# A change to a kernel

A Trainium2 kernel in Tile. Each change is traced through the code before it is run; then its result is given, and at the end why.

## The inputs

From the reference program:

~~~python
D_MODEL = 1024
BATCH = 1
SEQ = 256
DEPTH = 2
GRID_W = 64
CTX_LEN = 256
EPS = 1e-6
N_MOD = 6
F_GROUPS = 4
F_GROUP_DIM = 64
F_WIDTH = F_GROUPS * F_GROUP_DIM
NA_HEADS = 8
NA_HEAD_DIM = 64
NA_WIDTH = NA_HEADS * NA_HEAD_DIM
WIN_H = 8
WIN_W = 16
Q_BLOCK = 16
KEY_SPAN = Q_BLOCK + WIN_W
CONV_GROUPS = 4
CONV_GROUP_DIM = 64
CONV_WIDTH = CONV_GROUPS * CONV_GROUP_DIM
CONV_K = 3
N_BRANCH = 3
Q_OFF = F_WIDTH
K_OFF = Q_OFF + NA_WIDTH
V_OFF = K_OFF + NA_WIDTH
U_OFF = V_OFF + NA_WIDTH
B_OFF = U_OFF + CONV_WIDTH
C_OFF = B_OFF + CONV_WIDTH
G_OFF = C_OFF + CONV_WIDTH
PROJ_WIDTH = G_OFF + N_BRANCH * D_MODEL
SPLITS = (Q_OFF, K_OFF, V_OFF, U_OFF, B_OFF, C_OFF, G_OFF)
D_FF = 2816
N_EXPERTS = 8
TOP_K = 2
D_FF_EXPERT = 3584
N_DENSE = (DEPTH + 1) // 2
N_MOE = DEPTH // 2
kernel_name = "hybrid_fnet_natten_shortconv_moe_dit"
_drawn_inputs = setup_inputs
def setup_inputs(seed: int = 0) -> dict:
    key = jax.random.key(seed)
    ks = jax.random.split(key, 24)
    f32 = jnp.float32
    D = D_MODEL
    def nrm(k, shape, scale):
        return jax.random.normal(k, shape, f32) * scale
    return {
        "x": nrm(ks[0], (BATCH, SEQ, D), 1.0),
        "c": nrm(ks[1], (BATCH, D), 1.0),
        "ctx": nrm(ks[2], (BATCH, CTX_LEN, D), 1.0),
        "c_ctx": nrm(ks[3], (D,), 1.0),
        "norm1_g": 1.0 + nrm(ks[4], (DEPTH, D), 0.1),
        "norm2_g": 1.0 + nrm(ks[5], (DEPTH, D), 0.1),
        "w_ada": nrm(ks[6], (DEPTH, D, N_MOD * D), 0.5 * D ** -0.5),
        "b_ada": nrm(ks[7], (DEPTH, N_MOD * D), 0.01),
        "w_in": nrm(ks[8], (DEPTH, D, PROJ_WIDTH), D ** -0.5),
        "conv_w": nrm(ks[9], (DEPTH, CONV_K, CONV_WIDTH), CONV_K ** -0.5),
        "na_rpb": nrm(ks[10], (DEPTH, NA_HEADS, 2 * WIN_H - 1, 2 * WIN_W - 1), 0.1),
        "w_fourier": nrm(ks[11], (DEPTH, F_WIDTH, D), F_WIDTH ** -0.5),
        "w_na": nrm(ks[12], (DEPTH, NA_WIDTH, D), NA_WIDTH ** -0.5),
        "w_conv_out": nrm(ks[13], (DEPTH, CONV_WIDTH, D), CONV_WIDTH ** -0.5),
        "w_out": nrm(ks[14], (DEPTH, D, D), D ** -0.5),
        "ffn_w_gate": nrm(ks[15], (N_DENSE, D, D_FF), D ** -0.5),
        "ffn_w_up": nrm(ks[16], (N_DENSE, D, D_FF), D ** -0.5),
        "ffn_w_down": nrm(ks[17], (N_DENSE, D_FF, D), D_FF ** -0.5),
        "moe_router": nrm(ks[18], (N_MOE, D, N_EXPERTS), D ** -0.5),
        "moe_w_gate": nrm(ks[19], (N_MOE, N_EXPERTS, D, D_FF_EXPERT), D ** -0.5),
        "moe_w_up": nrm(ks[20], (N_MOE, N_EXPERTS, D, D_FF_EXPERT), D ** -0.5),
        "moe_w_down": nrm(ks[21], (N_MOE, N_EXPERTS, D_FF_EXPERT, D), D_FF_EXPERT ** -0.5),
        "final_g": 1.0 + nrm(ks[22], (D,), 0.1),
    }
def setup_inputs(seed=0):
    import zlib
    import numpy as np
    out = dict(_drawn_inputs(seed))
    spreads = {}
    factors = {}
    for name, (base, spread) in spreads.items():
        noise = np.random.default_rng([zlib.crc32(name.encode()), seed]).standard_normal(out[name].shape)
        drawn = base * np.exp(spread * noise) if base else spread * noise
        out[name] = jnp.asarray(drawn.astype(out[name].dtype))
    for name, factor in factors.items():
        out[name] = (out[name] * factor).astype(out[name].dtype)
    return out
~~~

## The kernel

This version passes the check below. Parts that the changes do not touch are left out, as marked.

~~~python
from contextlib import ExitStack
import numpy as np
import concourse.bass as bass
import concourse.tile as tile
from concourse import mybir
F32 = mybir.dt.float32
F32R = mybir.dt.float32r
I32 = mybir.dt.int32
U32 = mybir.dt.uint32
AF = mybir.ActivationFunctionType
ALU = mybir.AluOpType
AX = mybir.AxisListType
PE, ACT, DVE = mybir.EngineType.PE, mybir.EngineType.Activation, mybir.EngineType.DVE
TAIL = (PE, ACT)
CHAIN = {PE, DVE}
P = 128
D = 1024
KD = 8
S = 256
T = 512
L = 2
GW = 64
EPS = 1e-6
FF = 22
FF_GROUPS = ((0, 8), (8, 8), (16, 6))
NE = 8
FE = 7
NEG = -1e30
RING = 12
SCRATCH = 2048
HALVES = 5
SIDE = (0, 2, 2, 2, 2, 2, 3, 3)
SPLITS = (6, 9, 11, 13, 14, 14, 16, 16)
LAG = ((), (), (0, 1), (2,), (3, 4), (5,), (6,), (7,))
START = (("a0", 0), ("a0", 1), ("v", 0), ("a0", 2), ("a0", 3), ("qk", 2), ("a0", 4), ("a0", 5), ("v", 1), ("a0", 6), ("a0", 7), ("qk", 3))
DENSE = (("q1 k1", "f0", "f1", "A0 A1", "q2", "k2", "u0", "u1", "q3", "k3", "B0 B1", "c0", "c1", "b0", "b1", "", ""),
         ("f0", "f1 u0", "u1 q2", "k2", "A0 q3", "k3", "B0 c0", "c1 b0", "b1"))
EARLY = (("cc", (KD, 2)), ("sel2", (2,)), ("g1", (L, KD)), ("bada", (L, 48)), ("ident", (P,)))
LATER = (("g2", (L, KD)), ("gf", (KD,)), ("convw", (L, 2, 3)), ("tri", (P,)), ("iot", (P,)),
         ("router", (KD, 32)), ("sel8", (NE,)))
FOURIER = (("cd", (S,)), ("cl", (2, S)), ("nsl", (2, S)))
class Stream:
    def __init__(self, net, plan, ahead, parts, aside=0):
        self.aside = aside
        self.net, self.plan, self.ahead, self.parts = net, plan, ahead, parts
        self.units = [(i, j) for i, (_, _, nu, _, _) in enumerate(plan) for j in range(nu)]
        self.loaded, self.raws, self.halves = 0, {}, 0
        self.at, self.made, self.count, self.ready = 0, 0, 0, {}
        self.alive, self.kept, self.used = [], {}, []
        self.hold = len(self.units)
    def load(self, upto):
        nc = self.net.nc
        while self.loaded < min(upto, len(self.plan)):
            _, src, _, n, pool = self.plan[self.loaded]
            if pool is None:
                if self.halves == HALVES:
                    return
                self.halves += 1
            eng = nc.gpsimd if self.loaded < self.aside else nc.sync
            if pool is None:
                t = self.net.halves()
                for j in range(2):
                    eng.dma_start(t[j], src[:, j * D:(j + 1) * D])
            else:
                t = pool.tile([P, 2048], F32, tag="raw", name="raw")
# ... lines 66 to 68 left out
    def upto(self, n=None):
        self.hold = len(self.units) if n is None else n
        self.make()
    def make(self):
        net = self.net
        while self.made < self.hold:
            i, j = self.units[self.made]
            key, _, nu, n, _ = self.plan[i]
            whole = key[0] in ("a0", "at")
            if not whole and len(self.alive) == len(self.parts) or self.made > self.at + 8:
                return
            self.load(i + self.ahead)
            if i not in self.raws:
                return
            raw = self.raws[i]
            if whole:
                self.ready[self.made] = raw
            else:
                m = n // nu
                wh, wl = self.parts[self.count % len(self.parts)]
                h = wh.tile([P, 1024], F32R, tag="wh", name="wh")
                lo = wl.tile([P, 1024], F32R, tag="wl", name="wl")
                net.split(h[:, :m], lo[:, :m], raw[:, j * m:(j + 1) * m])
                self.ready[self.made] = (h, lo)
                self.alive.append(self.made)
                self.count += 1
            if j == nu - 1:
                del self.raws[i]
            self.made += 1
    def next(self, *key, keep=False):
        i, _ = self.units[self.at]
        assert self.plan[i][0] == key, (self.plan[i][0], key)
        self.free()
        u = self.ready.pop(self.at)
        self.halves -= self.plan[i][4] is None
        if keep:
            self.kept[id(u)] = self.at
        else:
            self.used = [self.at]
        self.at += 1
        return u
    def free(self, *units):
        for x in self.used + [self.kept.pop(id(u)) for u in units]:
            if x in self.alive:
                self.alive.remove(x)
        self.used = []
        self.make()
class Net:
    def __init__(self, nc, tc, es, a):
        self.nc, self.tc, self.a = nc, tc, a
        pool = lambda name, bufs=1, **kw: es.enter_context(tc.tile_pool(name=name, bufs=bufs, **kw))
        self.cst = pool("cst")
        self.wraw = pool("wraw", 3)
        self.wh = pool("wh", 4)
        self.wl = pool("wl", 4)
        self.ps = pool("ps", 8, space=bass.MemoryType.PSUM)
        self.tmp = pool("tmp", 2)
    def bank(self):
        return self.ps.tile([P, 512], F32, tag="ps", name="ps")
    def t2(self, dt=F32):
        return self.tmp.tile([P, T], dt, tag="t2", name="t2", bufs=5)
    def act(self, out, x, func, **kw):
        self.last = self.nc.scalar.activation(out, x, func, **kw).ins
    def after_last(self, inst):
        self.tc.add_manual_dep(inst.ins, self.last.name,
                               mybir.DependencyInfo(mybir.DependencyClass.NoSync, mybir.DependencyReason.DATA),
                               reason="table")
    def table(self, func):
        self.after_last(self.nc.scalar.preload_act_table(func))
    def split(self, h, lo, src):
        self.nc.scalar.copy(h, src)
        self.nc.vector.tensor_sub(lo, src, h.bitcast(F32))
    def mm3(self, ps, wh, wl, xh, xl, start, stop):
        nc = self.nc
        nc.tensor.matmul(ps, wh, xh, start=start, stop=False)
        nc.tensor.matmul(ps, wh, xl, start=False, stop=False)
        nc.tensor.matmul(ps, wl, xh, start=False, stop=stop)
    def unit_mm(self, todo, x, n0, n1, k0=0, nk=KD, ks=None):
        xh, xl = x
        for k in range(nk) if ks is None else ks:
            c = slice((k0 + k) * P, (k0 + k + 1) * P)
            for ps, (h, lo) in todo:
                self.mm3(ps[:, n0:n1], h[:, c], lo[:, c], xh(k)[:, n0:n1], xl(k)[:, n0:n1], k == 0, k == nk - 1)
def pairs(pool, n, name, dt, w=T, bufs=None):
    ts = [pool.tile([P, 2, w], dt, tag=f"w{w}", name=f"{name}{i}", bufs=bufs) for i in range((n + 1) // 2)]
    return lambda k: ts[k // 2][:, k % 2]
def side(l):
    if l == 0:
        blocks = iter(range(16, 48, 2))
        return [[(next(blocks), 2) for _ in range(n)] for n in SIDE]
    return [[(2 * i, 2 if i < 8 else 1)] for i in range(24)]
def make_plan(a, net):
    plan = []
    add = lambda key, src, nu=2, n=2048: plan.append((key, src, nu, n, None if key[0] == "a0" else net.wraw))
    def mixing(l, side):
        w = a["w_in"][l]
        if l == 0:
            for n, i in START:
                if n == "a0":
                    add((n, i), a["w_a0"][i], 1)
                else:
                    add((n, l), w[i])
        else:
            for n, i in (("qk", 2), ("qk", 3), ("v", 0), ("v", 1)):
                add((n, l), w[i])
        order = (("f", 6), ("qk", 4), ("u", 7), ("qk", 5), ("c", 9), ("b", 8))
        for i in (0, 1, 2, 3, 4, 5) if l == 0 else (0, 2, 1, 3, 4, 5):
            n, j = order[i]
            add((n, l), w[j])
        for m in range(KD):
            add(("gb", l), a["w_gb"][l, 2 * m])
            add(("gb", l), a["w_gb"][l, 2 * m + 1])
            for b, _ in side[m] if side else ():
                add(("at", l, b), a["w_at"][l, b // 2], 1)
        for g in range(4):
            add(("out", l), a["w_out"][l, g])
    mixing(0, side(0))
    side1 = side(1)
    for f0, nf in FF_GROUPS:
        for f in range(f0, f0 + nf):
            add(("gu",), a["w_gu"][f])
            for m, _ in side1[f]:
                add(("at", 1, m), a["w_at"][1, m // 2], 1)
        for g in range(4):
            n = 2 * nf * P
            add(("dn",), a["w_dn"][g, :, f0 * P * 2:f0 * P * 2 + n], 2, n)
            if f0 + nf == FF:
                for m, _ in side1[FF + g] if g < 2 else ():
                    add(("at", 1, m), a["w_at"][1, m // 2], 1)
    mixing(1, [])
    return plan
def expert_plan(a, pools):
    plan, n = [], 0
    steps = [(e, f) for e in range(NE) for f in range(FE)]
    for i in range(len(steps) + 1):
        srcs = []
        if i < len(steps):
            e, f = steps[i]
            srcs += [(("g", e, f), a["moe_g"][e, f, hf]) for hf in range(2)]
            srcs += [(("u", e, f), a["moe_u"][e, f, hf]) for hf in range(2)]
        if i > 0:
            e, f = steps[i - 1]
            srcs += [(("d", e, f), a["moe_d"][e, f, hf]) for hf in range(2)]
        for key, src in srcs:
            plan.append((key, src, 2, 2048, pools[n % len(pools)]))
            n += 1
    return plan
def build(nc, tc, a, out):
    with ExitStack() as es:
        net = Net(nc, tc, es, a)
        cst, tmp = net.cst, net.tmp
        st = Stream(net, make_plan(a, net), 3, [(net.wh, net.wl)] * 4)
        def packed(name, parts, pool, eng):
            sizes = [int(np.prod(sh)) for _, sh in parts]
            t = pool.tile([P, sum(sizes)], F32, name=name)
            eng.dma_start(t, a[name])
            views, o = [], 0
            for (_, sh), n in zip(parts, sizes):
# ... lines 227 to 229 left out
                if len(sh) == 3:
                    v = v.rearrange("p (a b c) -> p a b c", a=sh[0], b=sh[1])
                views.append(v)
                o += n
            return views
        cc, sel2, g1, bada, ident = packed("early", EARLY, cst, nc.scalar)
        first = ExitStack()
        ctx = first.enter_context(tc.tile_pool(name="ctx", bufs=1, reuse_waits="tile"))
        res = [p.tile([P, KD, S], F32, name=f"res{s}") for s, p in enumerate((cst, ctx))]
        def load_x(s):
            for k in range(0, KD, 4):
                nc.sync.dma_start(res[s][:, k:k + 4], a["xT"][:, s, k:k + 4])
        ones = cst.tile([P, P], F32, name="ones")
        nc.vector.memset(ones, 1.0)
        eps = cst.tile([P, 1], F32, name="eps")
        nc.vector.memset(eps, EPS)
        cs = ctx.tile([P, KD, 32], F32, name="cs")
        nc.vector.memset(cs, 0.0)
        net.act(cs[:, :, 0:2], cc, AF.Silu)
        net.table(AF.Sqrt)
        mods = [cst.tile([P, 48, 2], F32, name=f"mod{l}") for l in range(L)]
        sc0 = cst.tile([P, KD, 2], F32, name="sc0")
        def mod_first(k):
            w = st.next("a0", k)
            pm = net.bank()
            for kk in range(KD):
                q = kk % 4
                nc.tensor.matmul(pm[32 * q:32 * q + 32, :S], cs[:, kk, :], w[kk // 4][:, q * S:(q + 1) * S],
                                 start=kk < 4, stop=kk >= 4)
            row = net.t2()
            nc.scalar.copy(row[:, :S], pm[:, :S])
            return pm, row
        def mod_first_end(k, pm, row):
            pt = pm[:, S:S + 4].rearrange("p (a b) -> p a b", a=2)
            for j in range(2):
                nc.tensor.matmul(pt[:, j], row[:, j * P:(j + 1) * P], sel2, start=True, stop=True)
            nc.vector.tensor_tensor(mods[0][:, k:k + KD + 1:KD], pt,
                                    bada[:, 0, k:k + KD + 1:KD, None].to_broadcast([P, 2, 2]), op=ALU.add)
            nc.vector.scalar_tensor_tensor(sc0[:, k], mods[0][:, KD + k], 1.0,
                                           g1[:, 0, k:k + 1].to_broadcast([P, 2]), op0=ALU.add, op1=ALU.mult)
        def mod_blocks(l, m, ns, csb, junk):
            w = st.next("at", l, m)
            for j in range(2):
                for s in range(ns):
                    nc.vector.tensor_tensor_reduce(junk, w[:, j * D:(j + 1) * D], csb[s], 1.0,
                                                   bada[:, l, m + j:m + j + 1], ALU.mult, ALU.add,
                                                   mods[l][:, m + j, s:s + 1])
        def scales(l, which, g, ns=2):
            t = cst.tile([P, KD, 2], F32, name=f"sc{l}{which}")
            nc.vector.scalar_tensor_tensor(
                t[:, :, :ns], mods[l][:, (3 * which + 1) * KD:(3 * which + 2) * KD, :ns], 1.0,
                g[:, l, :, None].to_broadcast([P, KD, ns]), op0=ALU.add, op1=ALU.mult)
            return t
        acc = cst.tile([P, T], F32, name="acc")
        LAT, CTX, ALL = (0, S), (S, T), (0, T)
        lastsq = {}
        def square(k, cols):
            c = slice(*cols)
            sq = net.t2() if k else acc
            for c0 in range(cols[0], cols[1], S):
                nc.scalar.activation(sq[:, c0:c0 + S], res[c0 // S][:, k], AF.Square)
                lastsq[c0, c0 + S] = sq
            if 0 < k < KD - 1:
                nc.vector.tensor_add(acc[:, c], acc[:, c], sq[:, c])
        def rms(cols):
            pm = net.bank()
            n = (cols[1] - cols[0]) // P
            for t in range(n):
                c0 = cols[0] + t * P
                for x in (acc, lastsq[c0 // S * S, c0 // S * S + S]):
                    nc.tensor.matmul(pm[:, t:t + 1], x[:, c0:c0 + P], ones[:, 0:1], start=x is acc, stop=x is not acc)
            return root(pm[:, 0:n])
        def root(sums):
            rt = tmp.tile([P, 4], F32, tag="rt", name="rt", bufs=2)[:, :sums.shape[-1]]
            net.act(rt, sums, AF.Sqrt, bias=eps, scale=1.0 / D)
            nc.vector.reciprocal(rt, rt)
            return rt
        def spread(rt):
            n = rt.shape[-1]
            pm = net.bank()
            for t in range(n):
                nc.tensor.matmul(pm[:, t * P:(t + 1) * P], rt[:, t:t + 1].to_broadcast([P, P]), ident,
                                 start=True, stop=True)
            return pm[:, :n * P]
        R = {}
        def rstd(cols):
            R[cols[0]] = spread(rms(cols))
        def norm_chunk(l, which, sc, hx, k, *parts):
            t = net.t2()
            todo = [(cols[0] // S, slice(*cols), *(x(k)[:, cols[0]:cols[1]] for x in hx),
                     mods[l][:, 3 * which * KD + k, cols[0] // S:cols[0] // S + 1]) for cols in parts]
            with tc.high_priority() if k < 3 and LAT in parts else ExitStack():
                for s, c, _, _, _ in todo:
                    nc.vector.scalar_tensor_tensor(t[:, c], res[s][:, k], sc[:, k, s:s + 1], R[s * S],
                                                   op0=ALU.mult, op1=ALU.mult)
                for _, c, hh, _, sh in todo:
                    net.act(hh, t[:, c], AF.Identity, bias=sh)
                for _, c, hh, hl, sh in todo:
                    nc.vector.scalar_tensor_tensor(hl, t[:, c], sh, hh.bitcast(F32), op0=ALU.add, op1=ALU.subtract)
        def gated_add(l, which, m, pm, cols):
            for s in range(cols[0] // S, cols[1] // S):
                c = slice(s * S, s * S + S)
                nc.vector.scalar_tensor_tensor(
                    res[s][:, m], pm[:, c], mods[l][:, (3 * which + 2) * KD + m, s:s + 1], res[s][:, m],
                    op0=ALU.mult, op1=ALU.add)
        def project_out(l, which, unit, x, nk, m, cols, last, between=None):
            pm = net.bank()
            half = nk // 2
            net.unit_mm([(pm, unit)], x, cols[0], cols[1], 0, nk, range(half))
            if between:
                between()
            net.unit_mm([(pm, unit)], x, cols[0], cols[1], 0, nk, range(half, nk))
            gated_add(l, which, m, pm, cols)
            if last:
                square(m, cols)
        def into_norm(l, which, key, x, nk, m0):
            us = [st.next(*key, keep=True) for _ in range(2)]
            for j in range(2):
                project_out(l, which, us[j], x, nk, m0 + j, LAT, True)
            project_out(l, which, us[0], x, nk, m0, CTX, True)
            st.free(us[0])
            with tc.high_priority():
                rt = rms(LAT)
            def between():
                with tc.high_priority():
                    R[0] = spread(rt)
            project_out(l, which, us[1], x, nk, m0 + 1, CTX, True, between)
            st.free(us[1])
        later = []
        def mixing(act, den, to_gates, gate, own, l, wide, beside=None):
            last = l == L - 1
            nq = S if last else T
            streams = (0,) if last else (0, 1)
            hx = pairs(to_gates, KD, "hh", F32R), pairs(to_gates, KD, "hl", F32R)
            v = pairs(act, 4, "v", F32, T, wide)
            def project(unit, n):
                pm = net.bank()
                net.unit_mm([(pm, unit)], hx, 0, n)
                return pm
            def values(pv, unit, kk, i, ts=range(4)):
                (h, lo), k, c = unit, 2 * kk + i, slice(i * 512, i * 512 + 512)
                for t in ts:
                    r = slice(t * P, t * P + P)
                    net.mm3(pv[t], hx[0](k)[:, r], hx[1](k)[:, r], h[:, c], lo[:, c], k == 0, k == KD - 1)
            qs, ks = {}, {}
            def queries(c, pm):
                for j in range(2):
                    q = qs[2 * c + j] = den.tile([P, 2, nq], F32R, tag="q", name="q", bufs=4)
                    own, other = (slice(64 * x, 64 * x + 64) for x in (j, 1 - j))
                    near = c < 1 + l
                    for o in (own, other)[:1 + near]:
                        nc.scalar.mul(q[o, 0], pm[own, :nq], 0.125)
                    for o in (own, other)[:1 + near]:
                        nc.vector.scalar_tensor_tensor(q[o, 1], pm[own, :nq], 0.125, q[own, 0].bitcast(F32),
                                                       op0=ALU.mult, op1=ALU.subtract)
                    if not near:
                        nc.gpsimd.dma_start(q[other], q[own])
            def keys(c, pm):
                for j in range(2):
                    k = ks[2 * c + j] = den.tile([P, T], F32R, tag="k", name="k", bufs=4)
                    own, other = (slice(64 * x, 64 * x + 64) for x in (j, 1 - j))
                    nc.scalar.copy(k[own], pm[own])
                    nc.vector.tensor_sub(k[other], pm[own], k[own].bitcast(F32))
            def job_q(c):
                queries(c, project(st.next("qk", l), nq))
            def job_k(c):
                keys(c, project(st.next("qk", l), T))
            def job_f(c):
                nc.scalar.copy(zf[:, c, :nq], project(st.next("f", l), nq)[:, :nq])
            def job_u(c):
                nc.scalar.copy(zu[:, c, :nq], project(st.next("u", l), nq)[:, :nq])
            def job_c(c):
                pm = project(st.next("c", l), nq)
                u, x, w = zu[:, c], cx[:, c], later[2][:, l, c]
                nc.vector.tensor_mul(u[:, :nq], u[:, :nq], pm[:, :nq])
                nc.scalar.mul(x[:, :nq], u[:, :nq], w[:, 1:2])
                for s in streams:
                    b = s * S
                    nc.vector.scalar_tensor_tensor(x[:, b + 1:b + S], u[:, b:b + S - 1], w[:, 0:1],
                                                   x[:, b + 1:b + S], op0=ALU.mult, op1=ALU.add)
                    nc.vector.scalar_tensor_tensor(x[:, b:b + S - 1], u[:, b + 1:b + S], w[:, 2:3],
                                                   x[:, b:b + S - 1], op0=ALU.mult, op1=ALU.add)
            def job_b(c):
                pm = project(st.next("b", l), nq)
                x = cx[:, c, :nq]
                nc.vector.tensor_mul(x, x, pm[:, :nq])
                net.split(ych(c)[:, :nq], ycl(c)[:, :nq], x)
            gates = []
            def job_gate():
                pm = project(st.next("gb", l), nq)
                g = gate.tile([P, nq], F32, tag="g", name="g", bufs=3)
                net.act(g, pm[:, :nq], AF.Sigmoid)
                gates.append(g)
            abs_ = {}
            four = []
            def fourier_a(s):
                cd = four[0]
                ab = abs_[s] = act.tile([P, 2, 512], F32, tag="w512", name="ab", bufs=wide)
                for t in range(2):
                    pm = net.bank()
                    for c in range(2):
                        nc.tensor.matmul(pm[:, c * S:(c + 1) * S], zf[:, c, s * S + t * P:s * S + t * P + P],
                                         cd, start=True, stop=True)
                    nc.scalar.copy(ab[:, t], pm)
            def fourier_b(s):
                ab, (_, cl, nsl) = abs_[s], four
                pm = net.bank()
                for c in range(2):
                    for t in range(2):
                        nc.tensor.matmul(pm[:, c * S:(c + 1) * S], ab[:, t, c * S:c * S + P], cl[:, t],
                                         start=t == 0, stop=False)
                        nc.tensor.matmul(pm[:, c * S:(c + 1) * S], ab[:, t, c * S + P:c * S + 2 * P], nsl[:, t],
                                         start=False, stop=t == 1)
                for c in range(2):
                    net.split(yfh(c)[:, s * S:s * S + S], yfl(c)[:, s * S:s * S + S], pm[:, c * S:(c + 1) * S])
            prob, pts = {}, {}
            def scores(c, s, j):
                nk = T if s == 0 else S
                k0 = T - nk
                if s == 0:
                    bias = den.tile([P, 2, S], F32, tag="bias", name="bias", bufs=2)
# ... lines 451 to 457 left out
                for qt in range(2):
# ... lines 459 to 461 left out
                    m = tmp.tile([P, 4], F32, tag="sm", name="sm", bufs=6)
# ... lines 463 to 469 left out
            def turned(c, s, j):
                n = (T if s == 0 else S) // P
                pt = pts[c, s, j] = act.tile([P, 4, S], F32, tag="w512", name="pt", bufs=wide)
                for qt in range(2):
                    p = prob[c, s, j][qt]
                    tr = net.bank()
                    for i in range(n):
                        nc.tensor.transpose(tr[:, i * P:(i + 1) * P], p[:, i * P:(i + 1) * P], ident)
                    cp = nc.scalar.copy if qt == 0 else nc.vector.tensor_copy
                    cp(pt[:, :n, qt * P:(qt + 1) * P], tr[:, :n * P].rearrange("p (a b) -> p a b", b=P))
            def weighted(c, s):
                nk = T if s == 0 else S
                k0 = (T - nk) // P
                po = net.bank()
                for i in range(nk // P):
                    for j in range(2):
                        nc.tensor.matmul(po[64 * j:64 * j + 64, :S],
                                         v(k0 + i)[:, (2 * c + j) * 64:(2 * c + j) * 64 + 64],
                                         pts[c, s, j][:, i, :], start=i == 0, stop=i == nk // P - 1)
                net.split(ah(c)[:, s * S:s * S + S], al(c)[:, s * S:s * S + S], po[:, :S])
            if l == 0:
                keep = act.tile([P, 2, T], F32, tag="w512", name="keep", bufs=wide)
                def squares(s, k):
                    sq = sqs[s, k] = act.tile([P, 4, S], F32, tag="w512", name="sq", bufs=wide)
                    nc.scalar.activation(sq, res[s][:, k:k + 4], AF.Square)
                    for i in (2, 1) if k else (2,):
                        nc.vector.tensor_add(sq[:, :i], sq[:, :i], sq[:, i:2 * i])
                def sums(s, k):
                    if k == 0:
                        pr[s] = [net.bank() for _ in range(2)]
                    for t in range(2):
                        for i in range(1 if k else 2):
                            nc.tensor.matmul(pr[s][t][:, 0:1], sqs[s, k][:, i, t * P:(t + 1) * P], ones[:, 0:1],
                                             start=k == i == 0, stop=k > 0)
                def first_root(s):
                    rt = tmp.tile([P, 4], F32, tag="rt", name="rt", bufs=2)[:, :2]
                    for t in range(2):
                        net.act(rt[:, t:t + 1], pr[s][t][:, 0:1], AF.Sqrt, bias=eps, scale=1.0 / D)
                    nc.vector.reciprocal(rt, rt)
                    return rt
                def first_spread(s, rt):
                    r = R[s * S] = keep[:, 0, s * S:s * S + S]
                    nc.scalar.copy(r, spread(rt))
# ... lines 513 to 515 left out
                def take(key, n=2):
                    return [st.next(key, l, keep=True) for _ in range(n)]
                with tc.manual_schedule(engines={PE, ACT, DVE}):
                    st.upto(2)
# ... lines 520 to 567 left out
                c0 = 1
            else:
                qk = [st.next("qk", l, keep=True) for _ in range(4)]
                pb = [net.bank() for _ in range(4)]
                todo = list(zip(pb, qk))
# ... lines 573 to 589 left out
                for kk in range(4):
                    u = st.next("v", l)
                    for i in range(2):
                        values(pv, u, kk, i)
# ... lines 594 to 599 left out
            zf, zu, cx = (act.tile([P, 2, nq], F32, tag=f"w{nq}", name=n) for n in ("zf", "zu", "cx"))
            yfh, yfl = pairs(to_gates, 2, "yfh", F32R, nq), pairs(to_gates, 2, "yfl", F32R, nq)
            ych, ycl = pairs(to_gates, 2, "ych", F32R, nq), pairs(to_gates, 2, "ycl", F32R, nq)
            ah, al = pairs(to_gates, 4, "ah", F32R, nq), pairs(to_gates, 4, "al", F32R, nq)
            dense = iter(DENSE[l])
            jobs = {"q": job_q, "k": job_k, "f": job_f, "u": job_u, "c": job_c, "b": job_b,
                    "A": fourier_a, "B": fourier_b}
            def run():
                for w in next(dense).split():
                    jobs[w[0]](int(w[1]))
            run()
            prev = None
            for g in [(c, s, j) for c in range(4) for s in streams for j in range(2)]:
# ... lines 613 to 615 left out
                run()
                if prev and prev[2] == 1:
                    weighted(prev[0], prev[1])
                prev = g
# ... lines 620 to 625 left out
            if l == 0:
                csb = [den.tile([P, 2, nq], F32, tag="q", name="csb", bufs=4).rearrange("p a b -> p (a b)")
                       for _ in range(2)]
                junk = den.tile([P, D], mybir.dt.bfloat16, tag="k", name="junk", bufs=4)
                for x in range(2):
                    nc.gpsimd.dma_start(csb[x], a["cb"][:, x])
            for m in range(KD):
                for _ in range(len(gates), 3):
                    job_gate()
                br = st.next("gb", l)
                for i in (0, 2, 1):
                    x, k0, nk = branches[i]
                    pm = net.bank()
# ... lines 639 to 643 left out
                net.split(mh(m), ml(m), g)
                gates.clear()
                if l == 0:
                    if m == 0:
                        for x in range(2):
                            net.act(csb[x], csb[x], AF.Silu)
                    for b, ns in side(0)[m]:
                        mod_blocks(0, b, ns, csb, junk)
                if beside:
                    beside(m)
            return mh, ml
        def mixed(l, x, between=None):
            if l == 0:
                net.table(AF.Sqrt)
                for m in range(KD - 2):
                    project_out(l, 0, st.next("out", l), x, KD, m, ALL, True)
                into_norm(l, 0, ("out", l), x, KD, KD - 2)
            else:
                for m in range(KD):
                    project_out(l, 0, st.next("out", l), x, KD, m, LAT, True)
                    if m:
                        between(m - 1)
                between(KD - 1)
        def ffn(act, csb, junk, l):
            side1 = side(1)
            sc = scales(l, 1, later[0])
            hx = pairs(act, KD, "hh", F32R), pairs(act, KD, "hl", F32R)
            for f0, nf in FF_GROUPS:
                ih, il = pairs(act, nf, "ih", F32R), pairs(act, nf, "il", F32R)
                for f in range(f0, f0 + nf):
                    pg, pu = net.bank(), net.bank()
                    if f == 0:
                        ug, uu = [st.next("gu", keep=True) for _ in range(2)]
                        for i, cols in enumerate((LAT, CTX)):
                            for k in range(KD):
                                norm_chunk(l, 1, sc, hx, k, cols)
                                net.unit_mm([(pg, ug), (pu, uu)], hx, *cols, ks=(k,))
                                if cols == LAT and k == 2:
                                    rstd(CTX)
                                if cols == CTX and k == 3:
                                    net.table(AF.Silu)
                        st.free(ug, uu)
                    else:
                        net.unit_mm([(pg, st.next("gu"))], hx, 0, T)
                        net.unit_mm([(pu, st.next("gu"))], hx, 0, T)
                    sg = net.t2()
                    net.act(sg, pg, AF.Silu)
                    if f == 0:
                        for x in csb:
                            net.after_last(nc.scalar.activation(x, x, AF.Silu))
                    if f == FF - 1:
                        net.table(AF.Sqrt)
                    nc.vector.tensor_mul(sg, sg, pu)
                    net.split(ih(f - f0), il(f - f0), sg)
                    for m, ns in side1[f]:
                        mod_blocks(1, m, ns, csb, junk)
                end = f0 + nf == FF
                for m in range(KD - 2 if end else KD):
                    project_out(l, 1, st.next("dn"), (ih, il), nf, m, ALL, end)
                    if end and m in (1, 3):
                        for b, ns in side1[FF + m // 2]:
                            mod_blocks(1, b, ns, csb, junk)
                if end:
                    into_norm(l, 1, ("dn",), (ih, il), nf, KD - 2)
        with tc.tile_pool(name="den", bufs=1) as den, tc.tile_pool(name="act", bufs=22) as act:
            net.halves = lambda: [act.tile([P, 2, T], F32, tag=f"w{T}", name="a0").rearrange("p a b -> p (a b)")
                                  for _ in range(2)]
            st.load(1)
            for s in range(2):
                load_x(s)
            mixed(0, mixing(act, den, act, den, act, 0, 22))
        g2, gf, convw, tri, iot, router, sel8 = later
        late = lambda **kw: tc.tile_pool(reuse_waits="tile", **kw)
        with late(name="adm", bufs=1) as adm, late(name="ffn", bufs=24) as act:
            csb = adm.tile([P, 2, D], F32, name="csb")
            nc.gpsimd.dma_start(csb, a["cb"])
            junk = adm.tile([P, D], mybir.dt.bfloat16, name="junk")
            ffn(act, [csb[:, s] for s in range(2)], junk, 0)
        route_pool = es.enter_context(late(name="route", bufs=1, side="right"))
        route = Route(net, route_pool, res[0], mods[1], router, ident, ones, eps)
        with late(name="own", bufs=8, side="right") as own:
            with late(name="den1", bufs=1) as den, late(name="act1", bufs=3) as act, late(name="tog", bufs=8) as tog:
                x = mixing(act, den, tog, tog, own, 1, 6, route.shifts)
            first.close()
            more = lambda **kw: es.enter_context(late(**kw))
            ring = [more(name=f"ring{i}", bufs=1) for i in range(RING)]
            pre = more(name="pre", bufs=1)
            pools = ring + [net.wraw] * 3
            parts = [(net.wh, net.wl)] * 4
# ... lines 733 to 738 left out
        class Sums:
            def __init__(self):
                net.table(AF.Sqrt)
                self.banks = [net.bank() for _ in range(2)]
            def square(self, k):
                if k % 2 == 0:
                    self.sq = net.t2()
                sq = self.sq[:, k % 2 * S:k % 2 * S + S]
                nc.scalar.activation(sq, res[0][:, k], AF.Square)
                for t in range(2):
                    nc.tensor.matmul(self.banks[t][:, 0:1], sq[:, t * P:(t + 1) * P], ones[:, 0:1],
                                     start=k == 0, stop=k == KD - 1)
            def finish(self):
                rt = mo.tile([P, 2], F32, tag="frt", name="frt")
                for t in range(2):
                    nc.scalar.activation(rt[:, t:t + 1], self.banks[t][:, 0:1], AF.Sqrt, bias=eps, scale=1.0 / D)
                nc.vector.reciprocal(rt, rt)
                rb = spread(rt)
                o = pre.tile([P, KD, S], F32, tag="y", name="o")
                for k in range(0, KD, 2):
                    for j in range(2):
                        nc.vector.scalar_tensor_tensor(o[:, k + j], res[0][:, k + j], gf[:, k + j:k + j + 1], rb,
                                                       op0=ALU.mult, op1=ALU.mult)
                    nc.sync.dma_start(out[:, k:k + 2], o[:, k:k + 2])
# ... lines 763 to 766 left out
class Route:
    def __init__(self, net, pool, res, mods, router, ident, ones, eps):
        self.net, self.pool, self.res, self.mods, self.router = net, pool, res, mods, router
        self.ident, self.ones, self.eps = ident, ones, eps
        self.bias = pool.tile([P, NE], F32, name="bias")
    def shifts(self, k):
        net, nc = self.net, self.net.nc
        if k == 0:
            self.pb = net.bank()
        t = net.t2()[:, :P]
        nc.vector.tensor_scalar(t, self.ones, self.mods[:, 3 * KD + k, 0:1], None, op0=ALU.mult)
        nc.tensor.matmul(self.pb[:, :NE], t, self.router[:, k, :NE], start=k == 0, stop=k == KD - 1)
        if k == KD - 1:
            nc.vector.tensor_copy(self.bias, self.pb[:, :NE])
    def start(self, pre, sc):
        self.sc = sc
        self.x = pre.tile([P, KD, S], F32, tag="y", name="x")
    def chunk(self, k):
        net, nc = self.net, self.net.nc
# ... lines 786 to 799 left out
def experts(net, pre, mo, res, mods, route, rt, ident, ones, tri, iot, sel8):
    nc = net.nc
    rows = [pre.tile([P, 2, D], F32R, name=n) for n in ("rh", "rl")]
    def split_rows(q):
        for t in range(2):
            h, lo = (x[:, t, q * 512:(q + 1) * 512] for x in rows)
            nc.scalar.activation(h, route.rows[t][q], AF.Copy, scale=rt[:, t:t + 1])
            nc.vector.scalar_tensor_tensor(lo, route.rows[t][q], rt[:, t:t + 1], h.bitcast(F32),
                                           op0=ALU.mult, op1=ALU.subtract)
    xs = [mo.tile([P, KD, S], F32R, name=n) for n in ("xh", "xl")]
    def choose(e, base):
        of = mo.tile([P, 2, 2, P], F32R, tag="of", name="of")
        for i in range(2):
            for t in range(2):
                p = pos[:, t, e + i:e + i + 1]
                if base:
                    pb = mo.tile([P, 1], F32, tag="pb", name="pb", bufs=4)
                    nc.vector.tensor_scalar(pb, p, -float(base), None, op0=ALU.add)
                    p = pb
                nc.vector.tensor_scalar(of[:, t, i], iot, p, sel[:, t, e + i:e + i + 1],
                                        op0=ALU.is_equal, op1=ALU.mult)
        return of
    with net.tc.manual_schedule(engines=CHAIN):
        part = net.t2()
# ... lines 824 to 827 left out
        lg = mo.tile([P, 2, NE], F32, name="lg")
# ... lines 829 to 831 left out
        top = mo.tile([P, 2, 8], F32, name="top")
        idx = mo.tile([P, 2, 8], U32, name="idx")
        idf = mo.tile([P, 2, 8], F32, name="idf")
        m1 = mo.tile([P, 2, NE], F32, name="m1")
        sel = mo.tile([P, 2, NE], F32, name="sel")
# ... lines 837 to 851 left out
        pos = mo.tile([P, 2, NE], F32, name="pos")
# ... lines 853 to 855 left out
    def rest():
        w = mo.tile([P, 4, 2], F32, name="tw")
# ... lines 858 to 871 left out
        m = mo.tile([P, 1], F32, name="m")
        nc.vector.tensor_reduce(m, pc[:, :NE], axis=AX.X, op=ALU.max)
        nc.vector.tensor_copy(most, m)
    gate = mo.tile([P, 2, NE], F32, name="gate")
    most = mo.tile([P, 1], I32, name="most")
# ... lines 877 to 893 left out
    def prepare_end(e, of):
        of = of[:, :, e % 2].bitcast(F32)
        pm = net.bank()
        for t in range(2):
            nc.tensor.transpose(pm[:, t * P:(t + 1) * P], of[:, t], ident)
        for t in range(2):
            nc.tensor.matmul(pm[:, 2 * P:2 * P + 1], of[:, t], gate[:, t, e:e + 1], start=t == 0, stop=t == 1)
        oht = mo.tile([P, S], F32R, tag="oht", name="oht", bufs=2)
        nc.vector.tensor_copy(oht, pm[:, :S])
        gs = mo.tile([P, 1], F32, tag="gs", name="gs", bufs=2)
        nc.vector.tensor_copy(gs, pm[:, 2 * P:2 * P + 1])
        return oht, gs
    def run(st, base, Sums):
        steps = [(e, f) for e in range(NE) for f in range(FE)]
        py, sg, parts, ends = {}, {}, {}, {}
# ... lines 909 to 926 left out
        def turn(e, f):
            pt = net.bank()
            for j in range(4):
                nc.tensor.transpose(pt[:, j * P:(j + 1) * P], sg[e, f][:, j * P:(j + 1) * P], ident)
            ih, il = net.t2(F32R), net.t2(F32R)
            net.split(ih, il, pt)
            parts[e, f] = ih, il
# ... lines 934 to 949 left out
        def scatter(e, n):
            if n == 0:
                y[e] = pre.tile([P, 2, D], F32R, tag="y", name="y")
            (yh, yl), (_, gs) = (y[e][:, 0], y[e][:, 1]), ends[e]
            m = 256 if e == NE - 1 else 512
            for i in range(0, 512, m):
                c, src = slice(n * 512 + i, n * 512 + i + m), py[e][n][:, i:i + m]
                nc.scalar.activation(yh[:, c], src, AF.Copy, scale=gs)
                nc.vector.scalar_tensor_tensor(yl[:, c], src, gs, yh[:, c].bitcast(F32),
                                               op0=ALU.mult, op1=ALU.subtract)
        def add(e, n):
            oht, _ = ends[e]
            for q in (2 * n, 2 * n + 1):
                pm = net.bank()
                for j in range(2):
                    c = slice((2 * q + j) * P, (2 * q + j + 1) * P)
                    o = pm[:, j * S:(j + 1) * S]
                    nc.tensor.matmul(o, y[e][:, 0, c], oht, start=True, stop=False)
                    nc.tensor.matmul(o, y[e][:, 1, c], oht, start=False, stop=True)
                for j in range(2):
                    k = 2 * q + j
                    nc.vector.scalar_tensor_tensor(
                        res[:, k], pm[:, j * S:(j + 1) * S], mods[:, 5 * KD + k, 0:1], res[:, k],
                        op0=ALU.mult, op1=ALU.add)
# ... lines 974 to 1006 left out
def layout(i):
# ... lines 1008 to 1022 left out
    def units(w):
        k = w.shape[0] // P
        return w.reshape(k, P, -1, P).transpose(2, 1, 0, 3).reshape(-1, P, k * P)
    def paired(u):
        return c(u.reshape(-1, 2, P, u.shape[-1]).transpose(0, 2, 1, 3).reshape(-1, P, 2 * u.shape[-1]))
# ... lines 1028 to 1071 left out
    a["sel8"] = np.tile(np.eye(32, NE, dtype=f), (4, 1))
    a["tri"] = np.triu(np.ones((P, P), f), 1)
    a["iot"] = np.tile(np.arange(P, dtype=f), (P, 1))
# ... lines 1075 to 1077 left out
def kernel(**inputs):
# ... lines 1079 to 1083 left out
    for name, x in layout(inputs).items():
        arrays[f"in_{name}"] = x
        aps[name] = nc.dram_tensor(f"in_{name}", x.shape, mybir.dt.from_np(x.dtype), kind="ExternalInput").ap()
    out = nc.dram_tensor("out_0", (P, KD, S), F32, kind="ExternalOutput").ap()
# ... lines 1088 to 1093 left out
~~~

## The check

Each version is built for the chip and then run in the instruction-level simulator with its race detector on. The run must end, and the outputs must be finite and agree with the reference within bounds. A version can fail by a data race, a semaphore race, a deadlock, NaN or inf, wrong values, a read of memory that it has not written, or a refusal by the build. The simulator fills memory that was never written with NaN and refuses most reads of bytes that still belong to an earlier tile. Tile gives a tile its slot at its first write; tiles of one tag take their slots in the order in which the code first writes them, while other ready work may be reordered; a deadlock over slots is found when the kernel is built. The race detector takes semaphore waits and drains, with what follows from them, as order. Queue order serves between TensorE's matmuls and transposes, except in the row-tile case below; on another engine it does not order a compute instruction's write after an earlier compute instruction's read, whatever the distance. It also counts as data races, when nothing orders them, two engines on one PSUM bank and 32-partition quadrant, reads included; two matmuls from different row tiles of one tiling mode into one bank and quadrant; and two Pool instructions in which different Q7 cores both read or both write the same 16 partitions, the cores being counted from each operand's start partition. A wait on an engine's compute instruction covers its earlier compute instructions. Most reads of SBUF or PSUM bytes last written under another tensor's name are refused, padding included.

## Change 1, to the kernel above

~~~diff
--- before.py
+++ after.py
@@ -29,7 +29,7 @@
 RING = 12
 SCRATCH = 2048
 HALVES = 5
-SIDE = (0, 2, 2, 2, 2, 2, 3, 3)
+SIDE = ((0, 1, 1, 2, 1, 2, 1, 2), (1, 1, 0, 0))
 SPLITS = (6, 9, 11, 13, 14, 14, 16, 16)
 LAG = ((), (), (0, 1), (2,), (3, 4), (5,), (6,), (7,))
 START = (("a0", 0), ("a0", 1), ("v", 0), ("a0", 2), ("a0", 3), ("qk", 2), ("a0", 4), ("a0", 5), ("v", 1), ("a0", 6), ("a0", 7), ("qk", 3))
@@ -152,15 +152,20 @@
 def pairs(pool, n, name, dt, w=T, bufs=None):
     ts = [pool.tile([P, 2, w], dt, tag=f"w{w}", name=f"{name}{i}", bufs=bufs) for i in range((n + 1) // 2)]
     return lambda k: ts[k // 2][:, k % 2]
-def side(l):
-    if l == 0:
-        blocks = iter(range(16, 48, 2))
-        return [[(next(blocks), 2) for _ in range(n)] for n in SIDE]
-    return [[(2 * i, 2 if i < 8 else 1)] for i in range(24)]
+def sides():
+    first = iter([(0, b, 2) for b in range(16, 48, 2)])
+    merge, out = ([[next(first) for _ in range(n)] for n in x] for x in SIDE)
+    ffn = [[(1, 2 * i, 2 if i < 8 else 1)] for i in range(24)]
+    for i, x in enumerate(first):
+        ffn[3 * i + 2].append(x)
+    return merge, out, ffn
 def make_plan(a, net):
     plan = []
     add = lambda key, src, nu=2, n=2048: plan.append((key, src, nu, n, None if key[0] == "a0" else net.wraw))
-    def mixing(l, side):
+    def more(pieces):
+        for l, b, _ in pieces:
+            add(("at", l, b), a["w_at"][l, b // 2], 1)
+    def mixing(l, merge, out):
         w = a["w_in"][l]
         if l == 0:
             for n, i in START:
@@ -178,24 +183,22 @@
         for m in range(KD):
             add(("gb", l), a["w_gb"][l, 2 * m])
             add(("gb", l), a["w_gb"][l, 2 * m + 1])
-            for b, _ in side[m] if side else ():
-                add(("at", l, b), a["w_at"][l, b // 2], 1)
+            more(merge[m])
         for g in range(4):
             add(("out", l), a["w_out"][l, g])
-    mixing(0, side(0))
-    side1 = side(1)
+            more(out[g])
+    merge, out, side = sides()
+    mixing(0, merge, out)
     for f0, nf in FF_GROUPS:
         for f in range(f0, f0 + nf):
             add(("gu",), a["w_gu"][f])
-            for m, _ in side1[f]:
-                add(("at", 1, m), a["w_at"][1, m // 2], 1)
+            more(side[f])
         for g in range(4):
             n = 2 * nf * P
             add(("dn",), a["w_dn"][g, :, f0 * P * 2:f0 * P * 2 + n], 2, n)
-            if f0 + nf == FF:
-                for m, _ in side1[FF + g] if g < 2 else ():
-                    add(("at", 1, m), a["w_at"][1, m // 2], 1)
-    mixing(1, [])
+            if f0 + nf == FF and g < 2:
+                more(side[FF + g])
+    mixing(1, [[]] * KD, [[]] * 4)
     return plan
 def expert_plan(a, pools):
     plan, n = [], 0
@@ -267,7 +270,8 @@
                                     bada[:, 0, k:k + KD + 1:KD, None].to_broadcast([P, 2, 2]), op=ALU.add)
             nc.vector.scalar_tensor_tensor(sc0[:, k], mods[0][:, KD + k], 1.0,
                                            g1[:, 0, k:k + 1].to_broadcast([P, 2]), op0=ALU.add, op1=ALU.mult)
-        def mod_blocks(l, m, ns, csb, junk):
+        def mod_blocks(l, m, ns):
+            csb, junk = net.csb
             w = st.next("at", l, m)
             for j in range(2):
                 for s in range(ns):
@@ -629,6 +633,7 @@
                 junk = den.tile([P, D], mybir.dt.bfloat16, tag="k", name="junk", bufs=4)
                 for x in range(2):
                     nc.gpsimd.dma_start(csb[x], a["cb"][:, x])
+                net.csb = csb, junk
             for m in range(KD):
                 for _ in range(len(gates), 3):
                     job_gate()
@@ -647,8 +652,8 @@
                     if m == 0:
                         for x in range(2):
                             net.act(csb[x], csb[x], AF.Silu)
-                    for b, ns in side(0)[m]:
-                        mod_blocks(0, b, ns, csb, junk)
+                    for x in sides()[0][m]:
+                        mod_blocks(*x)
                 if beside:
                     beside(m)
             return mh, ml
@@ -657,6 +662,9 @@
                 net.table(AF.Sqrt)
                 for m in range(KD - 2):
                     project_out(l, 0, st.next("out", l), x, KD, m, ALL, True)
+                    if m % 2:
+                        for y in sides()[1][m // 2]:
+                            mod_blocks(*y)
                 into_norm(l, 0, ("out", l), x, KD, KD - 2)
             else:
                 for m in range(KD):
@@ -664,8 +672,8 @@
                     if m:
                         between(m - 1)
                 between(KD - 1)
-        def ffn(act, csb, junk, l):
-            side1 = side(1)
+        def ffn(act, l):
+            side = sides()[2]
             sc = scales(l, 1, later[0])
             hx = pairs(act, KD, "hh", F32R), pairs(act, KD, "hl", F32R)
             for f0, nf in FF_GROUPS:
@@ -689,20 +697,20 @@
                     sg = net.t2()
                     net.act(sg, pg, AF.Silu)
                     if f == 0:
-                        for x in csb:
+                        for x in net.csb[0]:
                             net.after_last(nc.scalar.activation(x, x, AF.Silu))
                     if f == FF - 1:
                         net.table(AF.Sqrt)
                     nc.vector.tensor_mul(sg, sg, pu)
                     net.split(ih(f - f0), il(f - f0), sg)
-                    for m, ns in side1[f]:
-                        mod_blocks(1, m, ns, csb, junk)
+                    for x in side[f]:
+                        mod_blocks(*x)
                 end = f0 + nf == FF
                 for m in range(KD - 2 if end else KD):
                     project_out(l, 1, st.next("dn"), (ih, il), nf, m, ALL, end)
                     if end and m in (1, 3):
-                        for b, ns in side1[FF + m // 2]:
-                            mod_blocks(1, b, ns, csb, junk)
+                        for x in side[FF + m // 2]:
+                            mod_blocks(*x)
                 if end:
                     into_norm(l, 1, ("dn",), (ih, il), nf, KD - 2)
         with tc.tile_pool(name="den", bufs=1) as den, tc.tile_pool(name="act", bufs=22) as act:
@@ -718,7 +726,8 @@
             csb = adm.tile([P, 2, D], F32, name="csb")
             nc.gpsimd.dma_start(csb, a["cb"])
             junk = adm.tile([P, D], mybir.dt.bfloat16, name="junk")
-            ffn(act, [csb[:, s] for s in range(2)], junk, 0)
+            net.csb = [csb[:, s] for s in range(2)], junk
+            ffn(act, 0)
         route_pool = es.enter_context(late(name="route", bufs=1, side="right"))
         route = Route(net, route_pool, res[0], mods[1], router, ident, ones, eps)
         with late(name="own", bufs=8, side="right") as own:
~~~

### Trace

**Step 1. Hunks in order.**
- `SIDE` becomes two tuples: ten layer-0 blocks during the merge and two during the out projection.
- `sides()` replaces `side(l)`. It returns `merge, out, ffn`, whose entries are triples (layer, block, streams). Leftover layer-0 blocks go to `ffn[3 * i + 2]`.
- `make_plan` gains `more(pieces)`, which adds `at` entries in pool `wraw`. They follow each `gb` pair, each `out` entry, each `gu` entry and the first two final `dn` entries.
- `mod_blocks` takes `csb, junk` from `net.csb`.
- `mixing` sets `net.csb` for l == 0 to `den` tiles of tags `q` and `k`.
- `mixed` calls `mod_blocks` after odd `m`.
- `ffn` drops its arguments and consumes `sides()[2]`. Before it, `net.csb` is reset to the `adm` tiles.

No PSUM bank, semaphore or tile shape changes.

**Step 2. What does `sides()` produce?**
`first` runs over 16, 18, ..., 46, which is 16 blocks. Unpacking the generator evaluates both tuples in order.
- Merge counts (0, 1, 1, 2, 1, 2, 1, 2) sum to 10. m=1 gives 16; m=2 gives 18; m=3 gives 20, 22; m=4 gives 24; m=5 gives 26, 28; m=6 gives 30; m=7 gives 32, 34.
- Out counts (1, 1, 0, 0) give g=0: 36 and g=1: 38.
- Four remain. i=0 puts 40 in `ffn[2]`, i=1 puts 42 in `ffn[5]`, i=2 puts 44 in `ffn[8]`, i=3 puts 46 in `ffn[11]`.

Every block appears exactly once, and `ffn` has 24 lists, so no index is out of range.

**Step 3. Does the plan order match the order of `st.next`?**
- Merge: each m has two `gb` entries of two units, so four units. Three `job_gate` calls and one `br` take them, then any `at` entries follow. `more(merge[m])` and `for x in sides()[0][m]` walk the same list.
- Out: entry g has two units, for m=2g and 2g+1. After m=1 the code runs `sides()[1][0]`, block 36; after m=3, block 38; after m=5 an empty list. g=3 is taken by `into_norm`, and its list is empty.
- FFN: after two `gu` units, f=2 takes (1, 4) and then (0, 40), the order in which `ffn[2]` holds them. f=8 takes (1, 16) and then (0, 44). The final `dn` entries take `side[22]` after m=1 and `side[23]` after m=3, with g=0 and g=1.

The assertion `self.plan[i][0] == key` holds at each place.

**Step 4. Are the operands of the moved `mod_blocks` live?**
In `mixed(0, ...)` the pools `den` and `act` are still open, because the call stands inside their `with`. The printed code makes no `q` or `k` tile after `csb` and `junk`. `csb[x]` received Silu at m == 0 of the merge, before block 36 is consumed. In `ffn`, `net.csb` points to `adm` tiles filled by `nc.gpsimd.dma_start(csb, a["cb"])`, and both rows get Silu at f == 0, before the f=0 pieces. Layer-0 blocks with ns=2 read `csb[0]` and `csb[1]`, so both exist. `junk` is only rewritten.

**Step 5. Could the doubled `at` entries starve `wraw`?**
`wraw` has three slots and the stream is three plan entries ahead. An `at` raw tile keeps its slot until its `tensor_tensor_reduce` has read it. The largest run is two consecutive `at` entries, in the merge at m=3, 5, 7 and in the FFN at f=2, 5, 8, 11. Each reads only its raw tile, `csb` and `bada`, and the consumer calls come in plan order. No read in this chain needs a later load, as printed. The body of `load` is partly left out, so a finer slot trace is unavailable.

**Step 6. Is each column of `mods[0]` written before its first reader during layer-0 attention?**
`mod_blocks(0, b, 2)` writes columns b and b+1. `gated_add(0, 0, m)` reads column `(3*0+2)*8+m`, so 16 to 23. Those were written by merge m=1 to 3, before `mixed`.

`scales(l, 1, ...)` reads columns `4*8` to `5*8`, so 32 to 39. Blocks 32 and 34 come in merge m=7, and 36 and 38 come after out m=1 and m=3. `scales` runs at the start of `ffn`, later than all of them.

`norm_chunk(l, 1, ...)` reads column `3*8+k`, so 24 to 31, written in merge m=4 to 6. These three readers are covered.

**Step 7. Are the gate columns 40 to 47 written before their first reader?**
The reader is `gated_add(l, which, m, pm, cols)` with l=0 and which=1. It reads `mods[l][:, (3 * which + 2) * KD + m, s:s + 1]`, column 40+m. `ffn` calls it through `project_out(l, 1, st.next("dn"), ...)` inside the loop over `FF_GROUPS`, after each group and not only after the last.

The first group is `(0, 8)`: f runs from 0 to 7.
- f=2: block 40 writes columns 40, 41.
- f=5: block 42 writes columns 42, 43.
- f=0, 1, 3, 4, 6, 7: no layer-0 block.

Then `for m in range(KD if not end)` runs m=0 to 7, as `end` is 0+8 == 22, false:
- m=0: column 40, written.
- m=3: column 43, written.
- m=4: column 44. Its writer is block 44 at f=8, in group `(8, 8)`, which the code reaches only after these eight projections.
- m=7: column 47. Its writer is block 46 at f=11, later still.

Could another instruction have filled column 44? `mod_first_end` writes `mods[0][:, k:k + KD + 1:KD]`, columns k and k+8, at most 15. `mods` is allocated once in `cst`, with no memset printed. Could the scheduler put block 44 first? The read stands first in the trace, so Tile records the later write as write-after-read and holds it behind the read. Placement cannot repair this.

**Step 8. What do these bytes hold, and where does it go?**
Columns 44 to 47 of `mods[0]` belong to a live `cst` tile and have never been written, so the simulator has them as NaN, not as another tile's bytes. `scalar_tensor_tensor` computes `pm * NaN + res[s][:, m]`, so `res[0][:, 4]` to `res[0][:, 7]` and the same columns of `res[1]` become NaN. Later additions keep it. The squares at the end of the FFN carry it into `rms` and from there into every normalised column of layer 1.

**Step 9. Weighing.**
Plan order, buffer lifetime and the attention-side columns hold. The certain fault is that gate columns 44 to 47 are consumed at the end of group 0, while their blocks are scheduled at f=8 and f=11. It occurs on every schedule and needs no race. The cause is a read before the write inside a live tile. The contents are NaN fill rather than an earlier tile's bytes, so the forecast is NaN appearing on the way. A report naming the unwritten read itself is the nearest alternative.

Verdict before the run: it produces NaN or inf (chance of passing: 3 in 100).

### Result

The version read memory that it had not written, or went out of bounds.

~~~text
RuntimeError: Attempt to read data for sbuf tensor mod0_88 (id: 12) accessed memory that's uninitialized
~~~

## Trying a fix

Step 7 found it: `mod0_88` is `mods[0]`, and the uninitialized read is gate columns 44 to 47 after group (0, 8). The line at fault is `ffn[3 * i + 2].append(x)`; a repair must put blocks 40 to 46 at f below 8.

~~~diff
--- before.py
+++ after.py
@@ -158,5 +158,5 @@
     ffn = [[(1, 2 * i, 2 if i < 8 else 1)] for i in range(24)]
     for i, x in enumerate(first):
-        ffn[3 * i + 2].append(x)
+        ffn[2 * i + 1].append(x)
     return merge, out, ffn
 def make_plan(a, net):
~~~

Blocks 40, 42, 44 and 46 now fall at f=1, 3, 5 and 7, after the Silu of `csb` at f=0 and before the first `dn` projection, so columns 40 to 47 are all written. Plan and consumer both use `sides()`, so the keys still match. The pairs of `at` entries come closer together in the three `wraw` slots, and a later fault could have been hidden; both risks look small. Chance of passing: 90 in 100.

The patched version passed the check.

The run confirms that all gate columns are written before use; it was not run on a chip. The patch cures the fault. Blocks 40 and 42 also move, though f=2 and f=5 were in time, and the spread into group `(8, 8)` is given up. "must put blocks 40 to 46 at f below 8" is too strong: larger counts in `SIDE` would do. The message names no column of `mod0_88`; by the code the first unwritten one read is column 44, at m=4, and the run stops at the first refused read.

## Why change 1 failed

The rule comes from the stated check: a version can fail by a read of memory that it has not written, even inside a live tile. Before the change the counts in `SIDE` summed to 16 within the merge, so every layer-0 block ran before `ffn` and no group's end could come too early. A chip would be harmed too, by the code alone (not run): whatever columns 44 to 47 happened to hold would scale `pm` into the residual of both streams.

The trace in hindsight. The cause was reached, but its symptom was not: the run stopped at the read itself, while the forecast was NaN. Step 7 decided it.

Step 7 misquotes "`for m in range(KD if not end)`"; the code is `for m in range(KD - 2 if end else KD)`, and the count of eight trips is still right. Step 8, "`res[0][:, 4]` to `res[0][:, 7]` ... become NaN" with the two sentences after it, and step 9, "the forecast is NaN appearing on the way", are false for this check: the access is refused, so nothing is computed from it. Step 5 rested on the partly left-out body of `load`; the patched version settles that only for its own order of blocks.

To carry over. When a change postpones pieces of a precomputed table into a later loop, list for each column the trip that writes it and the first trip that reads it. Include readers that run at the end of every group, not only of the last. Where a VectorE instruction reads SBUF bytes that have never been written, expect a refused read before any NaN.
